# A change to a kernel

A Trainium2 kernel in raw Bass. Each change is traced through the code before it is run; then its result is given, and at the end why.

## The inputs

From the reference program:

~~~python
D_MODEL = 1024
BATCH = 1
SEQ = 1024
DEPTH = 1
DEC_BATCH = 8
DEC_SEQ = 1
PAST_LEN = 2048
PAGE_SIZE = 128
NSA_HEADS = 8
NSA_KV_HEADS = 2
NSA_HPG = NSA_HEADS // NSA_KV_HEADS
HEAD_DIM = 64
CMP_LEN = 32
CMP_STRIDE = 16
CMP_RATIO = CMP_LEN // CMP_STRIDE
CMP_HIDDEN = 256
SEL_BLOCK = 64
SEL_TOPK = 16
WINDOW = 512
Q_BLOCK = 128
SEL_BIG = 1e9
HG_HEADS = 4
HG_DK = 128
HG_DV = 128
HG_CHUNK = 64
REL_BUCKETS = 32
REL_MAX_DIST = 4096
D_FF = ((8 * D_MODEL // 3 + 127) // 128) * 128
CONV_W = 3
DN_ALPHA = (2.0 * DEPTH) ** 0.25
DN_BETA = (8.0 * DEPTH) ** -0.25
LN_EPS = 1e-5
NSA_QW = NSA_HEADS * HEAD_DIM
NSA_KVW = NSA_KV_HEADS * HEAD_DIM
HG_KW = HG_HEADS * HG_DK
HG_VW = HG_HEADS * HG_DV
IN_SIZES = (NSA_QW,) + (NSA_KVW,) * 6 + (3 * NSA_HEADS, HG_KW, HG_KW, HG_VW, HG_VW, 2 * D_MODEL)
D_IN = sum(IN_SIZES)
kernel_name = "nsa_hgrn2_parallel_deepnorm_adaln_step"
~~~

The reference program's inputs, by name, type and shape:

~~~text
x_prompt: float32 [1, 1024, 1024]
x_sample: float32 [8, 1, 1024]
cache_cmp_k: float32 [1, 160, 128, 2, 64]
cache_cmp_v: float32 [1, 160, 128, 2, 64]
cache_sel_k: float32 [1, 160, 128, 2, 64]
cache_sel_v: float32 [1, 160, 128, 2, 64]
cache_win_k: float32 [1, 8, 512, 2, 64]
cache_win_v: float32 [1, 8, 512, 2, 64]
state_hgrn: float32 [1, 8, 4, 128, 128]
state_ffn_conv: float32 [1, 8, 2, 2816]
page_table: int32 [8, 16]
c_prompt: float32 [1, 1024]
c_sample: float32 [8, 1024]
rel_table: float32 [32, 8]
hg_lower_bounds: float32 [2, 512]
w_ada: float32 [1, 1024, 6144]
b_ada: float32 [1, 6144]
w_in: float32 [1, 1024, 5400]
cmp_w1: float32 [1, 2, 2048, 256]
cmp_b1: float32 [1, 2, 256]
cmp_w2: float32 [1, 2, 256, 64]
cmp_b2: float32 [1, 2, 64]
cmp_pe: float32 [1, 2, 32, 64]
w_nsa_o: float32 [1, 512, 1024]
hg_norm_w: float32 [1, 128]
w_hg_o: float32 [1, 512, 1024]
w_out: float32 [1, 1024, 1024]
ln1_g: float32 [1, 1024]
ln1_b: float32 [1, 1024]
w_up: float32 [1, 1024, 2816]
w_gate: float32 [1, 1024, 2816]
conv_w: float32 [1, 3, 2816]
conv_b: float32 [1, 2816]
w_down: float32 [1, 2816, 1024]
ln2_g: float32 [1, 1024]
ln2_b: float32 [1, 1024]
~~~

## The kernel

This version passes the check below. Parts that the changes do not touch are left out, as marked.

~~~python
from contextlib import ExitStack
import math
import numpy as np
import concourse.bass as bass
from concourse import mybir
ALU = mybir.AluOpType
ACT = mybir.ActivationFunctionType
AX = mybir.AxisListType
F32 = mybir.dt.float32
F32R = mybir.dt.float32r
I32 = mybir.dt.int32
U32 = mybir.dt.uint32
P = 128
D = 1024
KD = D // P
L = 1024
NT = L // P
NB = 8
# ... lines 19 to 39 left out
QSCALE = -(HD ** -0.5)
NTAB = BUCKETS + 1
W_TOEP, W_WTOEP = L, WIN + P
R_TOEP, R_WTOEP = W_TOEP + P - 1, W_WTOEP + P - 1
# ... lines 44 to 57 left out
def constants():
    c = {}
    c["c_ident"] = np.eye(P, dtype=np.float32)
    full = np.arange(R_TOEP) - (P - 1)
    win = np.arange(R_WTOEP) - (P - 1)
    c["c_oh_prompt"] = onehot(np.concatenate([buckets(full), np.where(win >= WIN, BUCKETS, buckets(win))]))
# ... lines 64 to 87 left out
def build(nc, a, o):
# ... lines 89 to 100 left out
    def sb(where, name, shape, dt=F32, side=None):
        return where.enter_context(nc.sbuf_tensor(name, shape, dt, side=side))
    with ExitStack() as ctx:
        PS = ctx.enter_context(nc.psum_tensor("PS", [P, 8, 512], F32))
# ... lines 105 to 107 left out
        m["adaT"] = sb(ctx, "adaT", [P, 6 * KD, NB + 1])
# ... lines 109 to 113 left out
        m["x1"] = nc.dram_tensor("x1_rows", [T, D], F32)
# ... lines 115 to 187 left out
class Count:
    def __init__(self, eng, sem, n=0):
        self.eng, self.sem, self.n = eng, sem, n
    def __call__(self, ins):
        self.n += 1
        ins.then_inc(self.sem, 1)
# ... lines 194 to 196 left out
    def then(self, ins):
        self(ins)
        self.wait()
LATE = (4, 5, 6, 7, 8, 9, 10, 11)
def modulation_and_norm(nc, a, o, m, PS, sem):
    ident, adaT, hTh, hTl, epsc, cT, bT, gsum = (m[x] for x in ("ident", "adaT", "hTh", "hTl", "epsc", "cT", "bT", "gsum"))
# ... lines 203 to 211 left out
    with ExitStack() as st:
        def sb(name, shape, dt=F32):
            return st.enter_context(nc.sbuf_tensor(name, shape, dt))
# ... lines 215 to 242 left out
        def _(pe):
# ... lines 244 to 275 left out
            for pair in range(2):
                for n in (2 * pair, 2 * pair + 1):
                    rows_of(n)
                    rows_back(n)
                for k in range(4 * pair, 4 * pair + 4):
# ... lines 281 to 287 left out
        def _(act):
# ... lines 289 to 300 left out
            for pair in range(2):
                row_copy(2 * pair)
                row_copy(2 * pair + 1)
                act.wait_ge(mods_ready, pair + 1)
                for k in range(4 * pair, 4 * pair + 4):
                    n = 2 * k
                    act.wait_ge(xT_done, n + 1)
                    act.activation(hT[:, k, 0:512], PS[:, 2 + n % 4, :], ACT.Identity, bias=adaT[:, k, NB:NB + 1],
                                   scale=sc1[:, k, NB:NB + 1]).then_inc(hT_even, 1)
        @block.vector
        def _(v):
# ... lines 312 to 337 left out
            def mods(pair):
                v.wait_ge(rowT_done, 2 * pair + 2)
                for q, t0 in enumerate((4 * pair, KD + 4 * pair)):
                    own(v.tensor_tensor(adaT[:, t0:t0 + 4, :], PS[:, pair, 36 * q:36 * q + 36].rearrange("p (t n) -> p t n", n=9),
                                        bT[:, t0:t0 + 4, None].to_broadcast([P, 4, 9]), ALU.add))
                own.wait()
                v.tensor_scalar(sc1[:, 4 * pair:4 * pair + 4, :], adaT[:, KD + 4 * pair:KD + 4 * pair + 4, :], 1.0, None, ALU.add)\
                    .then_inc(mods_ready, 1)
                v.wait_ge(mods_ready, pair + 1)
            def high(k, c):
                v.tensor_copy(hTh[:, k, c].bitcast(F32R), hT[:, k, c]).then_inc(hi_done, 1)
            for pair in range(2):
                mods(pair)
                for k in range(4 * pair, 4 * pair + 4):
                    n = 2 * k + 1
                    v.wait_ge(xT_done, n + 1)
                    v.tensor_scalar(hT[:, k, 512:1024], PS[:, 2 + n % 4, :], sc1[:, k, NB:NB + 1], adaT[:, k, NB:NB + 1],
# ... lines 355 to 362 left out
            own.then(v.tensor_tensor(hT[:, :, L:T], hT[:, :, L:T], adaT[:, 0:KD, 0:NB], ALU.add))
# ... lines 364 to 372 left out
class SplitWeights:
    def __init__(self, nc, st, sem, name, width, placed=None):
        if placed is None:
            self.raw = st.enter_context(nc.sbuf_tensor(name + "_raw", [P, 2, 4, width], F32))
            self.hi = st.enter_context(nc.sbuf_tensor(name + "_hi", [P, 2, KD, width], F32))
            self.lo = st.enter_context(nc.sbuf_tensor(name + "_lo", [P, 2, KD, width], F32))
        else:
            self.raw = placed[0]
            self.hi, self.lo = (placed[1][:, :, x, :, :] for x in range(2))
# ... lines 382 to 386 left out
    def high(self, act, u, landed, free=None, cols=256):
        if free is not None:
            act.wait_ge(*free)
        for s in range(2):
            act.wait_ge(self.raw_in[s], landed)
            act.activation(r32(self.hi[:, u % 2, 4 * s:4 * s + 4, 0:cols]), self.raw[:, s, :, 0:cols], ACT.Copy).then_inc(self.hi_done, 1)
    def low(self, pool, u, landed, cols=256):
        for s in range(2):
# ... lines 395 to 397 left out
            pool.tensor_tensor(r32(self.lo[:, u % 2, k, 0:cols]), self.raw[:, s, :, 0:cols], self.hi[:, u % 2, k, 0:cols],
# ... lines 399 to 407 left out
def products(pe, PS, events, weights, mm_done, even_read, odd_read, h_in=()):
# ... lines 409 to 421 left out
def of_w(weights, u, c0, cols):
    return lambda k: (weights.hi[:, u % 2, k, c0:c0 + cols], weights.lo[:, u % 2, k, c0:c0 + cols])
def project_attention(nc, a, o, m, PS, sem):
# ... lines 425 to 428 left out
    with ExitStack() as st:
# ... lines 430 to 444 left out
        KVQ = 3 * (NT + 1)
# ... lines 446 to 497 left out
        def read(eng, e, done):
# ... lines 499 to 501 left out
            if eng is nc.scalar:
                ins = eng.activation(dst[e], src, ACT.Copy, scale=1.0 if e < KVQ else QSCALE)
            elif e < KVQ:
                ins = eng.tensor_copy(dst[e], src)
            else:
                ins = eng.tensor_scalar(dst[e], src, QSCALE, None, ALU.mult)
            ins.then_inc(done, 1)
# ... lines 509 to 536 left out
def compress(nc, a, o, m, PS, sem):
    ident, kcT, vc, kcTp, vcp, Qz, Qd, qT, rowsI = (m[x] for x in ("ident", "kcT", "vc", "kcTp", "vcp", "Qz", "Qd", "qT", "rows"))
    adaT, cT, bT, gsum = (m[x] for x in ("adaT", "cT", "bT", "gsum"))
# ... lines 540 to 542 left out
    for which in range(2):
# ... lines 544 to 554 left out
    (idx_mm, idx_ready, small_mm, pe_ready, hb_ready, q_ready, tr_done, even_read, odd_read, d1_done, d2_done, sum_ready,
     l1_done, m2_read, summed, gelu_done, l2_done, l2_read, dve, sc_done) = (sem("cp_" + x) for x in (
         "idx_mm", "idx_ready", "small_mm", "pe_ready", "hb_ready", "q_ready", "tr_done", "even_read", "odd_read", "d1_done", "d2_done",
         "sum_ready", "l1_done", "m2_read", "summed", "gelu_done", "l2_done", "l2_read", "dve", "sc_done"))
    landed = [16 * (n // RING + 1) for n in range(len(loads))]
    with ExitStack() as st:
        def sb(name, shape, dt=F32):
            return st.enter_context(nc.sbuf_tensor(name, shape, dt))
# ... lines 563 to 565 left out
        X = sb("XT", [P, 2, 3, 8, M3])
# ... lines 567 to 623 left out
        def _(pool):
# ... lines 625 to 650 left out
            for n in range(len(loads)):
                if n + RING < len(loads):
                    pool.wait_ge(tr_done, 4 * (n + 1))
# ... lines 654 to 659 left out
        def chunk_transposes(pe, n):
            pe.wait_ge(raw_in[n % RING], landed[n])
            c = NCP + 1 if loads[n][1] is None else CH
            for q in range(4):
# ... lines 664 to 670 left out
                last.then_inc(tr_done, 1)
# ... lines 672 to 770 left out
        def read_chunks(eng, odd, done):
            for n in range(SEL0):
# ... lines 773 to 777 left out
                for half in range(2):
                    G = 4 * n + 2 * half + odd
                    eng.wait_ge(tr_done, G + 1)
                    for g in range(KV):
                        src = PS[HD * g:HD * g + HD, G % 3, :].rearrange("p (j n) -> p j n", n=P)[:, :, 0:2 * w].rearrange("p j (m x) -> p j x m", x=2)
                        d = X[HD * odd:HD * odd + HD, u % 2, 0:2, 4 * half:4 * half + 4, (2 * i + g) * w:(2 * i + g + 1) * w]
                        ins = copy(eng, odd, d.rearrange("p x j m -> p j x m"), src)
                    ins.then_inc(done, 1)
                yield n
        def read_keys(eng, odd, done):
            for k in range(NB):
# ... lines 789 to 793 left out
                for half in range(2):
                    q = 2 * half + odd
                    eng.wait_ge(tr_done, 4 * n + q + 1)
# ... lines 797 to 827 left out
        def _(v):
# ... lines 829 to 893 left out
            def late(u):
                if u in late_at:
# ... lines 896 to 898 left out
                    v.tensor_tensor(adaT[:, t0:t0 + 4, :], PS[:, 7, 0:36].rearrange("p (t n) -> p t n", n=9),
# ... lines 900 to 920 left out
def decode_attention(nc, a, o, m, PS, sem):
# ... lines 922 to 939 left out
    with ExitStack() as st:
        def sb(name, shape, dt=F32):
            return st.enter_context(nc.sbuf_tensor(name, shape, dt))
# ... lines 943 to 968 left out
        I = sb("imp_group", [R, PAST // SELB])
# ... lines 970 to 1206 left out
def prompt_attention(nc, a, o, m, PS, sem):
# ... lines 1208 to 1226 left out
    (dve, qk_done, scored, exp_done, coef_done, spread_done, tr_done, even_read, odd_read, pv_done,
     o_scaled, o_added, pool_own, c_clear) = (sem("pt_" + x) for x in (
         "dve", "qk_done", "scored", "exp_done", "coef_done", "spread_done", "tr_done",
         "even_read", "odd_read", "pv_done", "o_scaled", "o_added", "pool_own", "c_clear"))
    toep_in, h_in = [sem("pt_toep_in0"), sem("pt_toep_in1")], sem("pt_h_in")
    with ExitStack() as st:
        def sb(name, shape, dt=F32):
            return st.enter_context(nc.sbuf_tensor(name, shape, dt))
# ... lines 1235 to 1263 left out
        def _(pool):
            pool.dma_start(r32(m["hTh"][:, :, :]), r32(m["h_hi_dram"][:, :, :])).then_inc(h_in, 16)
            def add_branches(n):
                j, i = steps[n]
                pool.wait_ge(o_scaled, n + 1)
                pool.tensor_tensor(cT[:, 0, :], cT[:, 0, :], cT[:, 1, :], ALU.add).then_inc(pool_own, 1)
                pool.wait_ge(pool_own, n + 1)
                pool.tensor_tensor(oT[:, j, P * i:P * i + P], cT[:, 0, :], cT[:, 2, :], ALU.add).then_inc(o_added, 1)
            for n in range(NS):
                pool.wait_ge(coef_done, n + 1)
                if n:
                    pool.wait_ge(tr_done, first[KV * n])
# ... lines 1276 to 1282 left out
        def _(pe):
# ... lines 1284 to 1309 left out
            def transposes(n, g):
# ... lines 1311 to 1313 left out
                for G in range(first[KV * n + g], first[KV * n + g + 1]):
# ... lines 1315 to 1329 left out
                    last.then_inc(tr_done, 1)
# ... lines 1331 to 1359 left out
        def copy_groups(eng, n, g, odd, done):
            for G in range(first[KV * n + g], first[KV * n + g + 1]):
# ... lines 1362 to 1364 left out
                eng.wait_ge(tr_done, G + 1)
# ... lines 1366 to 1376 left out
        def _(act):
# ... lines 1378 to 1380 left out
            def full(n, g):
# ... lines 1382 to 1389 left out
            for g in range(KV):
                full(0, g)
            for g in range(KV):
                near(0, g)
            for n in range(NS):
                if n + 1 < NS:
                    for g in range(KV):
                        full(n + 1, g)
# ... lines 1398 to 1404 left out
        def _(v):
# ... lines 1406 to 1411 left out
            def full(n, g):
# ... lines 1413 to 1417 left out
                if n >= 2:
                    v.wait_ge(tr_done, first[KV * (n - 1)])
# ... lines 1420 to 1448 left out
            for g in range(KV):
                full(0, g)
# ... lines 1451 to 1453 left out
            for n in range(NS):
                if n + 1 < NS:
                    for g in range(KV):
                        full(n + 1, g)
# ... lines 1458 to 1574 left out
def hgrn_and_merge(nc, a, o, m, PS, sem, at):
# ... lines 1576 to 1587 left out
    nw_in, sd_done, sd_dec, rec_done, scaled, scaled_dec, tr_done, normed = (sem("hn_" + x) for x in (
        "nw_in", "sd_done", "sd_dec", "rec_done", "scaled", "scaled_dec", "tr_done", "normed"))
# ... lines 1590 to 1595 left out
    with ExitStack() as st:
        E = at("decays", [P, 3, L], 18592)
        X = at("X", [P, 3, L], 30880)
# ... lines 1599 to 1690 left out
        def _(pool):
            for x in range(2):
                pool.memset(att[:, x, :, :], 0.0).then_inc(att_zero, 1)
            for J in range(jobs):
# ... lines 1695 to 1699 left out
                if w < LEV:
                    ins = pool.tensor_tensor(halves(X[:, J % 3], h, w)[0], halves(E[:, J % 3], h, w)[0], halves(k, h, w)[0], ALU.mult)
                elif w == 7:
                    if h >= 2:
                        pool.wait_ge(chunk_done, NT * (h - 1))
                    ins = pool.tensor_tensor(Qb[:, h % 2], E[:, J % 3], q, ALU.mult)
                else:
                    ins = pool.tensor_tensor(X[:, J % 3], E[:, J % 3], k, ALU.mult)
                ins.then_inc(mul_done, 1)
# ... lines 1709 to 1726 left out
        def _(pe):
# ... lines 1728 to 1752 left out
            for h in range(HH + 1):
                for w in range(9):
                    if h < HH:
                        J = 9 * h + w
# ... lines 1757 to 1796 left out
            for e in range(EARLY - 1, len(gates)):
# ... lines 1798 to 1808 left out
                if e in norm_after:
                    n = norm_after.index(e)
                    pe.wait_ge(scaled, 4 * (n // 4 + 1))
# ... lines 1812 to 1817 left out
                    last.then_inc(tr_done, 1)
# ... lines 1819 to 1841 left out
                if e == dec_after:
# ... lines 1843 to 1845 left out
                    last.then_inc(tr_done, 1)
# ... lines 1847 to 1954 left out
        def _(v):
            own = Count(v, dve)
            def diff(J):
# ... lines 1958 to 1961 left out
                if w < LEV:
                    b0, b1 = halves(b, h, w)
# ... lines 1964 to 1966 left out
                    v.tensor_tensor(e1, b1, ref, ALU.subtract).then_inc(diff_done, 1)
# ... lines 1968 to 1978 left out
            def pick(h, w):
                J = 9 * h + w
# ... lines 1981 to 2003 left out
                    v.scalar_tensor_tensor(S[:, c % 2, :], S[:, (c - 1) % 2, :], eend[:, h, c:c + 1], PS[:, 6 + n % 2, 0:DV],
                                           ALU.mult, ALU.add).then_inc(state_done, 1)
            v.tensor_scalar(nref[:, :, :], lf[:, :, 0:L].rearrange("p h (c n) -> p h c n", n=P)[:, :, :, P // 2 - 1], -1.0, None, ALU.mult)\
                .then_inc(nref_ready, 1)
            diff(1)
            multiply(0)
            for J in range(9 * (HH + 1)):
                h, w = divmod(J, 9)
                if J + 2 < jobs and (w + 2) % 9 not in (0, 7):
                    diff(J + 2)
                if J + 1 < jobs and (w + 1) % 9 < LEV:
                    multiply(J + 1)
                if h < HH and 2 <= w < 8:
                    pick(h, w)
                if h and w:
                    state(h - 1, w - 1)
            v.wait_ge(kr_mm, 1)
            v.tensor_copy(kr[:, :, :], PS[0:NB, 6, :].rearrange("p (h k) -> p h k", h=HH)).then_inc(kr_ready, 1)
            v.wait_ge(sd_done, 1)
            v.reciprocal(ss[:, 0:HH * NT], ss[:, 0:HH * NT]).then_inc(rec_done, 1)
            v.wait_ge(rec_done, 1)
            for t in range(NT):
                o3 = iv[:, t, :].rearrange("p (h v) -> p h v", h=HH)
                v.tensor_tensor(o3, o3, ss[:, HH * t:HH * t + HH].unsqueeze(2).to_broadcast([P, HH, DV]), ALU.mult).then_inc(scaled, 1)
            def decay(h):
                v.wait_ge((s_in0, s_in1)[h % 2], 16 * (h // 2 + 1))
                v.tensor_tensor(Sd[:, h % 2], Sd[:, h % 2], fd[:, h, :].unsqueeze(2).to_broadcast([P, NB, DV]), ALU.mult).then_inc(decayed, 1)
            def inputs(h):
                if h:
                    v.wait_ge(outer_done, h)
                v.tensor_tensor(im[:, :, :], iv[0:NB, NT, DV * h:DV * h + DV].unsqueeze(1).to_broadcast([NB, NB, DV]),
                                ident[0:NB, 0:NB].unsqueeze(2).to_broadcast([NB, NB, DV]), ALU.mult).then_inc(i_ready, 1)
            v.wait_ge(nw_in, 16)
            for n in range(8):
                v.wait_ge(tr_done, n + 1)
                d = ohT[:, n % 4, 512 * (n // 4):512 * (n // 4) + 512]
                v.scalar_tensor_tensor(d, PS[:, 6 + n % 2, :], nw[:, 0:1], d, ALU.mult, ALU.mult).then_inc(normed, 1)
                if n == 3:
                    decay(0)
                    inputs(0)
                if n == 5:
                    decay(1)
            for h in range(HH):
                v.wait_ge(decayed, h + 1)
                v.wait_ge(outer_done, h + 1)
                src = PS[:, 6:8, :].rearrange("p x (b v) -> p (x b) v", v=DV)
                v.tensor_tensor(Sd[:, h % 2], Sd[:, h % 2], src, ALU.add).then_inc(new_state, 1)
                if h + 1 < HH:
                    inputs(h + 1)
                v.wait_ge(ov_done, h + 1)
                v.tensor_copy(oc[:, h, :], PS[:, 6, 0:NB]).then_inc(oc_read, 1)
                if h + 2 < HH:
                    decay(h + 2)
            v.wait_ge(sd_dec, 1)
            own.then(v.reciprocal(ss[0:NB, HH * NT:], ss[0:NB, HH * NT:]))
            o3 = iv[0:NB, NT, :].rearrange("p (h v) -> p h v", h=HH)
            v.tensor_tensor(o3, o3, ss[0:NB, HH * NT:].unsqueeze(2).to_broadcast([NB, HH, DV]), ALU.mult).then_inc(scaled_dec, 1)
            v.wait_ge(tr_done, 9)
            d = ohT[:, :, L:T]
            v.scalar_tensor_tensor(d, PS[:, 6, 0:HH * NB].rearrange("p (h b) -> p h b", h=HH), nw[:, 0:1], d, ALU.mult, ALU.mult).then_inc(normed, 1)
            v.wait_ge(normed, 9)
            for n in range(3):
                c = slice(W3 * n, W3 * n + W3)
                for b in range(2):
                    v.wait_ge(o_hi, 2 * n + b + 1)
                    v.tensor_tensor(r32(ol[:, 4 * b:4 * b + 4, c]), branch[b][:, :, c], oh[:, 4 * b:4 * b + 4, c], ALU.subtract)\
                        .then_inc(o_low, 1)
            v.wait_ge(gate_read, len(gates))
            for e, (u, j, n, b) in enumerate(events):
                d = (G1 if b else G)[:, 2 * u + j, W3 * n:W3 * n + W3]
                v.wait_ge(mm_done, e + 1)
                v.tensor_tensor(d, d, PS[:, e % 8, 0:W3], ALU.mult).then_inc(second if b else first, 1)
                if b:
                    g = G[:, 2 * u + j, W3 * n:W3 * n + W3]
                    v.wait_ge(first, e // 2 + 1)
                    v.wait_ge(second, e // 2 + 1)
                    v.tensor_tensor(g, g, d, ALU.add).then_inc(mixed, 1)
def output_projection(nc, a, o, m, PS, sem, low):
    ident, adaT, mix, epsc, x1, h2h, h2l, w_high, w_low = (m[x] for x in ("ident", "adaT", "mix", "epsc", "x1", "h2h", "h2l", "w_high", "w_low"))
    raw, wgh, wgl, cw, oldT = (m[x] for x in ("ff_raw", "ff_wh", "ff_wl", "ff_cw", "ff_old"))
# ... lines 2084 to 2095 stand in the diff
    LO, HI = slice(0, 512), slice(512, D)
    with ExitStack() as st:
        y = low("x1_sb", [P, 3, D], 33024)
        z = low("x1_norm", [P, D], 45312)
        h2 = low("h2_tile", [P, 2, KD, P], 49408)
        gB = low("gate_all", [P, D], 57600)
        gr = low("gate_rows", [NB + 1, D], 61696)
        g1 = low("ln1_g_sb", [P, D], 90624)
        b1 = low("ln1_b_sb", [P, D], 94720)
        scf = low("scale_f1", [P, KD, NB + 1], 140288)
        one = low("prompt_row", [NB + 1, P], 140576)
        st6 = low("stats1", [P, 2, 2, 6], 141088)
        mv = low("mv1", [P, 2, 2], 141184)
        sd = low("sd1", [P, 2], 141216)
        st6b = low("stats2", [P, 2, 2, 6], 141248)
        mvb = low("mv2", [P, 2, 2], 141344)
        sdb = low("sd2", [P, 2], 141376)
        tmp = raw[:, 2, :]
        old, cwR = low("conv_state_rows", [2 * NB, FF], 45312), low("conv_rows", [4 * FT, P], 141408)
        block = st.enter_context(nc.Block())
        def cols(s):
            return slice(P * seq[s], P * seq[s] + rows[s])
        def pair(s):
            return 2 * ((s + 1) % 2)
        def modulated(s):
            return (h2[:, s % 2, :, 0:rows[s]], h2h[:, :, cols(s)], h2l[:, :, cols(s)])
        @block.sync
        def _(sp):
            def load(s):
                t = seq[s]
                if s >= 3:
                    sp.wait_ge(x1_out[s % 3], 16 * (s // 3))
                    sp.wait_ge(norm2_done, s - 2)
                src = a["x_prompt"][0, P * t:P * t + P, :] if t < NT else a["x_sample"][:, 0, :]
                sp.dma_start(y[0:rows[s], s % 3, :], src).then_inc(x_in[s % 3], 16)
            def store(s):
                t = seq[s]
                sp.wait_ge(scaled, s + 1)
                if s == LASTS:
                    sp.wait_ge(high_scaled, 2)
                sp.dma_start(x1[P * t:P * t + rows[s], :], y[0:rows[s], s % 3, :]).then_inc(x1_out[s % 3], 16)
            sp.dma_start(one[:, :], a["c_prompt_row"][:, :]).then_inc(one_in, 16)
            sp.dma_start(old[:, :], a["state_ffn_conv"][0].rearrange("b j f -> (b j) f")).then_inc(k_in, 16)
            sp.dma_start(cwR[0:3 * FT, :], a["conv_w"][0].rearrange("j (f p) -> (j f) p", p=P)).then_inc(k_in, 16)
            sp.dma_start(cwR[3 * FT:4 * FT, :], a["conv_b"][0].rearrange("(f p) -> f p", p=P)).then_inc(k_in, 16)
            for s in range(3):
                load(s)
            sp.dma_start(g1[:, :], a["ln1_g"].to_broadcast([P, D])).then_inc(c_in, 16)
            sp.dma_start(b1[:, :], a["ln1_b"].to_broadcast([P, D])).then_inc(c_in, 16)
            sp.wait_ge(mix_lo, len(seq) + 1)
            for n, (name, f) in enumerate((("w_up", 0), ("w_gate", 0))):
                src = a[name][0].rearrange("(k p) n -> p k n", p=P)[:, :, P * f:P * f + P]
                sp.dma_start(raw[:, n, :].rearrange("p (k n) -> p k n", k=KD), src).then_inc(ff["raw_in"][n], 16)
            for s in range(len(seq)):
                store(s)
                if s + 3 < len(seq):
                    load(s + 3)
            for q in range(3):
                sp.wait_ge(x1_out[q], 16 * 3)
        @block.tensor
        def _(pe):
            for k in range(KD):
                last = pe.transpose(PS[0:NB + 1, 4 + k // 4, P * (k % 4):P * (k % 4) + P], adaT[:, 2 * KD + k, :], ident[:, :])
            last.then_inc(gr_mm, 1)
            def passes(s, k, c):
                (hi, lo), (wh, wl) = (x[:, k, cols(s)] for x in (h2h, h2l)), (x[k][:, c] for x in (w_high, w_low))
                return ((hi, wh), (hi, wl), (lo, wh))
            def half_rows(s, half):
                for k in range(KD):
                    if half == 0 and k % 4 == 0:
                        pe.wait_ge(mix_lo, s + 2 if s else k // 4 + 1)
                    for i, (x_, w_) in enumerate(passes(s, k, slice(512 * half, 512 * half + 512))):
                        last = pe.matmul(PS[:, pair(s) + half, :], r32(x_), r32(w_), start=k + i == 0, stop=k == KD - 1 and i == 2)
                return last
            def decode_rows(s):
                pe.wait_ge(mix_lo, s + 2)
                for k in range(KD):
                    for i in range(3):
                        for q in range(4):
                            x_, w_ = passes(s, k, slice(DQ * q, DQ * q + DQ))[i]
                            last = pe.matmul(PS[32 * q:32 * q + NB, pair(s), 0:DQ], x_, w_, start=k + i == 0, stop=k == KD - 1 and i == 2)
                return last
            def transpose(s):
                r = rows[s]
# ... lines 2180 to 2187 stand in the diff
                last.then_inc(tr_done, 1)
# ... lines 2189 to 2195 stand in the diff
                        last = pe.matmul(PS[:, 2 * kind + n, 0:T // 3], r32(wt[:, kind, k, :]), r32(ht[:, k, hc]), start=k + i == 0, stop=k == KD - 1 and i == 2)
                last.then_inc(ff["mm_done"], 1)
            for s in range(len(seq)):
                if s >= 2:
                    pe.wait_ge(res_done, s - 1)
                if s == DEC:
                    transpose(s - 2)
                    decode_rows(s).then_inc(mm_done, 1)
                    continue
                half_rows(s, 0)
                if s >= 2:
                    transpose(s - 2)
                half_rows(s, 1).then_inc(mm_done, 1)
                if s == 0:
                    pe.wait_ge(one_in, 16)
                    pe.wait_ge(gr_read, 1)
                    for half in range(2):
                        last = pe.matmul(PS[:, 6 + half, :], one[:, :], gr[:, 512 * half:512 * half + 512], start=True, stop=True)
                    last.then_inc(gb_mm, 1)
                    pe.wait_ge(k_in, 16 * 3)
                    pe.transpose(PS[:, 4, 0:4 * FT], cwR[:, :], ident[0:4 * FT, 0:4 * FT])
                    for f in range(FT):
                        last = pe.transpose(PS[:, 5, 2 * NB * f:2 * NB * f + 2 * NB], old[:, P * f:P * f + P], ident[0:2 * NB, 0:2 * NB])
                    last.then_inc(k_mm, 1)
                if s == 1:
                    pe.wait_ge(gb_read, 1)
                    pe.wait_ge(k_read, 2)
            pe.wait_ge(res_done, LASTS)
            first_feed(0, 0)
            transpose(LASTS - 1)
            first_feed(0, 1)
            pe.wait_ge(res_done, LASTS + 1)
            first_feed(1, 0)
            transpose(LASTS)
            first_feed(1, 1)
        @block.scalar
        def _(act):
            def split_high(s, k):
                act.activation(h2h[:, k, cols(s)].bitcast(F32R), mix[:, k, cols(s)], ACT.Copy).then_inc(mix_hi, 1)
            def deviation(s, sd_, mv_, stat, std):
                r, b = rows[s], s % 2
                act.wait_ge(stat, s + 1)
                act.activation(sd_[0:r, b:b + 1], mv_[0:r, b, 1:2], ACT.Sqrt, bias=epsc[0:r, :]).then_inc(std, 1)
            def modulate(s):
# ... lines 2240 to 2253 stand in the diff
                act.wait_ge(ff["raw_in"][kind], 16)
                act.activation(r32(wgh[:, kind, :, :]), raw[:, kind, :].rearrange("p (k n) -> p k n", k=KD), ACT.Copy).then_inc(ff["hi_done"], 1)
            split_high(0, slice(0, 4))
            split_high(0, slice(4, 8))
            for s in range(1, len(seq)):
                split_high(s, slice(0, KD))
            for s in range(len(seq)):
                deviation(s, sd, mv, stat_done, std_done)
                deviation(s, sdb, mvb, stat2_done, std2_done)
                if s >= 1:
                    if s - 1 != DEC:
                        modulate(s - 1)
# ... lines 2266 to 2272 stand in the diff
            def lower(s):
                full, hi, lo = modulated(s)
                pool.wait_ge(h2_hi, s + 1)
                pool.tensor_tensor(lo.bitcast(F32R), full, hi, ALU.subtract).then_inc(h2_lo, 1)
            def feed_low(kind):
                pool.wait_ge(ff["hi_done"], kind + 1)
                pool.wait_ge(ff["raw_in"][kind], 16)
                pool.tensor_tensor(r32(wgl[:, kind, :, :]), raw[:, kind, :].rearrange("p (k n) -> p k n", k=KD), wgh[:, kind, :, :], ALU.subtract)\
                    .then_inc(ff["lo_done"], 1)
            pool.wait_ge(c_in, 32)
            for s in range(len(seq)):
                r = rows[s]
                c = slice(0, D) if s < LASTS else LO
                pool.wait_ge(norm_done, s + 1)
                pool.tensor_tensor(y[0:r, s % 3, c], y[0:r, s % 3, c], g1[0:r, c], ALU.mult).then_inc(pool_own, 1)
                pool.wait_ge(pool_own, s + 1)
                pool.tensor_tensor(y[0:r, s % 3, c], y[0:r, s % 3, c], b1[0:r, c], ALU.add).then_inc(scaled, 1)
                if s >= 1:
                    lower(s - 1)
                if s in (2, 3):
                    feed_low(s - 2)
        @block.vector
        def _(v):
            own = Count(v, dve)
            def split_low(n, s, k):
                v.wait_ge(mix_hi, n + 1)
                v.tensor_tensor(h2l[:, k, cols(s)].bitcast(F32R), mix[:, k, cols(s)], h2h[:, k, cols(s)], ALU.subtract).then_inc(mix_lo, 1)
            split_low(0, 0, slice(0, 4))
            split_low(1, 0, slice(4, 8))
            v.wait_ge(gr_mm, 1)
            v.tensor_copy(gr[:, :], PS[0:NB + 1, 4:6, :].rearrange("p a n -> p (a n)")).then_inc(gr_read, 1)
            own(v.tensor_scalar(scf[:, :, :], adaT[:, 4 * KD:5 * KD, :], 1.0, None, ALU.add))
            for s in range(1, len(seq)):
                split_low(s + 1, s, slice(0, KD))
            v.wait_ge(gb_mm, 1)
            v.tensor_copy(gB[:, :], PS[:, 6:8, :].rearrange("p a n -> p (a n)")).then_inc(gb_read, 1)
            v.wait_ge(mix_lo, len(seq) + 1)
            v.wait_ge(k_mm, 1)
            v.tensor_copy(cw[:, :], PS[:, 4, 0:4 * FT]).then_inc(k_read, 1)
            v.tensor_copy(oldT[:, :, :, :].rearrange("p f b j -> p (f b j)"), PS[:, 5, 0:16 * FT]).then_inc(k_read, 1)
            v.wait_ge(gb_read, 1)
            v.wait_ge(gr_read, 1)
            own.wait()
            def statistics(src, s6, mv_, stat):
                for half in range(2):
                    own(v.bn_stats(s6[:, half, :], src[:, 512 * half:512 * half + 512]))
                own.wait()
                v.bn_aggr(mv_, s6).then_inc(stat, 1)
            def normalize(dst, src, mv_, sd_, std, n):
                v.wait_ge(std, n)
                own.then(v.reciprocal(sd_, sd_))
                return v.tensor_scalar(dst, src, mv_[:, 0:1], sd_, ALU.subtract, ALU.mult)
# ... lines 2325 to 2330 stand in the diff
            for s in range(len(seq)):
                r, b = rows[s], s % 2
                yt, tm = y[0:r, s % 3, :], tmp[0:r, :]
                v.wait_ge(mm_done, s + 1)
                v.wait_ge(x_in[s % 3], 16 * (s // 3 + 1))
                if s == DEC:
                    for q in range(4):
                        v.tensor_copy(tm[:, DQ * q:DQ * q + DQ], PS[32 * q:32 * q + NB, pair(s), 0:DQ]).then_inc(dec_moved, 1)
                    v.wait_ge(dec_moved, 4)
                    v.tensor_tensor(tm, tm, gr[0:NB, :], ALU.mult).then_inc(gated, 1)
                else:
                    v.tensor_tensor(tm, PS[:, pair(s):pair(s) + 2, :].rearrange("p a n -> p (a n)"), gB[:, :], ALU.mult).then_inc(gated, 1)
                v.wait_ge(gated, s + 1)
                v.scalar_tensor_tensor(yt, yt, ALPHA, tm, ALU.mult, ALU.add).then_inc(res_done, 1)
                v.wait_ge(res_done, s + 1)
                statistics(yt, st6[0:r, b], mv[0:r, b], stat_done)
# ... lines 2347 to 2358 stand in the diff
                    v.wait_ge(tr_done, s)
# ... lines 2360 to 2375 stand in the diff
    RAW, GRP, AR = 3, 3, 4
    raw_in, mm_done, hi_done, lo_done = (m["ff_sems"][x] for x in ("raw_in", "mm_done", "hi_done", "lo_done"))
    stored = [sem("fd_stored0"), sem("fd_stored1")]
    x_in, actd_done, dec_done, w_scaled, gate_in, dec_read = (
        sem("fd_" + x) for x in ("x_in", "actd_done", "dec_done", "w_scaled", "gate_in", "dec_read"))
    high_scaled, high_shifted, g2_copied = sem("fd_high_scaled"), sem("fd_high_shifted"), sem("fd_g2_copied")
    LO, HI = slice(0, 512), slice(512, D)
    (c_in, c_mm, c_read, dve, up_read, conv_done, gelu_done, gate_read, act_hi, act_lo, new_read, new_stored,
     acc_read, g2_in, b2_in, stat_done, std_done, rec_done, norm_done, scaled, pool_own, last_read) = (
        sem("fu_" + x) for x in ("c_in", "c_mm", "c_read", "dve", "up_read", "conv_done", "gelu_done", "gate_read",
                                 "act_hi", "act_lo", "new_read", "stored", "acc_read", "g2_in", "b2_in",
                                 "stat_done", "std_done", "rec_done", "norm_done", "scaled", "pool_own", "last_read"))
    up_dram, gate_dram = (a[x][0].rearrange("(k p) n -> p k n", p=P) for x in ("w_up", "w_gate"))
    down_dram = a["w_down"][0].rearrange("(f p) n -> p f n", p=P)
    W3 = T // 3
    TP = tuple((W3 * n, W3) for n in range(3))
    rows = [slice(0, P)] * NT + [slice(64, 64 + NB)]
    tiles = [NT] + list(range(NT))
    units = [("up", 0), ("gate", 0)]
    for f in range(FT):
        units += [("up", f + 1), ("gate", f + 1)] * (f + 1 < FT) + [("down", f)]
    unit = {u: n for n, u in enumerate(units)}
    groups = [list(range(0, (FT - 1) % GRP + 1))]
    while groups[-1][-1] < FT - 1:
        groups.append(list(range(groups[-1][-1] + 1, groups[-1][-1] + 1 + GRP)))
    group_of = {f: g for g, fs in enumerate(groups) for f in fs}
    NG = len(groups)
    order = []
    for f in range(FT):
        order += [("up", f), ("gate", f)]
        if f == 0:
            order.append(("gates", 0))
        if f:
            order.append(("dec", f - 1))
        if f % 4 == 3 or f == FT - 1:
            order.append(("new", f))
        if f and group_of[f - 1] != group_of[f]:
            order.append(("down", group_of[f - 1]))
    order += [("last", 0), ("dec", FT - 1), ("down", NG - 1)]
    pieces = {"up": 3, "gate": 3, "new": 1, "last": 1, "gates": 2, "dec": 0, "down": 2 * NT}
    BANKS, DQ = 7, 256
    before = [("up", 0, 0), ("up", 0, 1), ("gate", 0, 0), ("gate", 0, 1)]
    outputs = before + [(kind, x, n) for kind, x in order for n in range(pieces[kind]) if (kind, x, n) not in before]
    at = {out: e for e, out in enumerate(outputs)}
    with ExitStack() as st:
        def sb(name, shape, dt=F32):
            return st.enter_context(nc.sbuf_tensor(name, shape, dt))
        raw, wgh, wgl, cw, oldT = (m[x] for x in ("ff_raw", "ff_wh", "ff_wl", "ff_cw", "ff_old"))
        y = low("y_sum", [P, NT + 1, D], 0)
        wdh, wdl = low("w_down_hi", [P, GRP, D], 36864), low("w_down_lo", [P, GRP, D], 49152)
        acth, actl = low("act_hi", [P, AR, T], 61440), low("act_lo", [P, AR, T], 77952)
        gB = low("gate_prompt_f", [P, D], 94464)
        upl = low("up_last", [P, 2, FT], 98560)
        st6 = low("stats3", [P, 2, 2, 6], 98752)
        mv, sd, nb = low("mv3", [P, 2, 2], 98848), low("sd3", [P, 2], 98880), low("minus_mean", [P, 2], 98912)
        upd = low("up_dec", [P, FT, NB], 129408)
        actd = low("act_dec", [P, FT, NB], 130112)
        up = low("up_sb", [P, L + 2], 130816)
        cv = low("conv_sb", [P, T], 134944)
        wds = low("w_down_scaled", [P, D], 139072)
        gr, newR = y[0:NB + 1, NT, :], y[32:32 + NB, NT, 0:4 * P]
        lastR = up[0:2 * FT, 0:P]
        one = low("prompt_row_f", [NB + 1, P], 77952 + 4 * T * (AR - 1))
        DR = slice(64, 64 + NB)
        drow, grow, ydec = cv[DR, 0:D], up[DR, 0:D], y[DR, NT, :]
        g2, b2 = raw[:, unit["gate", FT - 1] % RAW, :], raw[:, unit["down", FT - 2] % RAW, :]
        block = st.enter_context(nc.Block())
        def r(ap):
            return ap.bitcast(F32R)
        def store_new(sp, f, n):
            sp.wait_ge(new_read, n + 1)
            c = P * (f - f % 4)
            sp.dma_start(o["ffn_conv_s"][0, :, 1, c:P * (f + 1)], newR[:, 0:P * (f + 1) - c]).then_inc(new_stored, 16)
        def raw_free(eng, n):
            kind, f = units[n]
            if kind == "down":
                eng.wait_ge(w_scaled, f + 1)
                eng.wait_ge(dec_done, f + 1)
            else:
                eng.wait_ge(lo_done, n + 1)
        @block.sync
        def _(sp):
# ... lines 2458 to 2483 left out
            for n, t in enumerate(tiles):
                sp.wait_ge(scaled, n + 1)
# ... lines 2486 to 2495 left out
        def _(pe):
            for k in range(KD):
                last = pe.transpose(PS[0:NB + 1, 6 + k // 4, P * (k % 4):P * (k % 4) + P], adaT[:, 5 * KD + k, :], ident[:, :])
# ... lines 2499 to 2584 left out
        def _(act):
# ... lines 2586 to 2622 left out
            act.activation(PS[:, BANKS, :], g2[:, HI], ACT.Copy).then_inc(g2_copied, 1)
            for n, t in enumerate(tiles):
# ... lines 2625 to 2628 left out
                act.activation(y[q, t, :], y[q, t, :], ACT.Identity, bias=nb[q, b:b + 1], scale=sd[q, b:b + 1]).then_inc(norm_done, 1)
        @block.gpsimd
        def _(pool):
# ... lines 2632 to 2659 left out
            for n, t in enumerate(tiles):
                q = rows[t]
                if n:
                    pool.wait_ge(scaled, n)
# ... lines 2664 to 2666 left out
                pool.wait_ge(norm_done, n + 1)
                pool.tensor_tensor(y[q, t, LO], y[q, t, LO], g2[q, LO], ALU.mult).then_inc(pool_own, 1)
                pool.wait_ge(pool_own, n + 1)
                if t < NT - 1 or t == NT:
                    pool.wait_ge(high_scaled, n + 1)
                    pool.tensor_tensor(y[q, t, :], y[q, t, :], b2[q, :], ALU.add).then_inc(scaled, 1)
                else:
                    pool.tensor_tensor(y[q, t, LO], y[q, t, LO], b2[q, LO], ALU.add).then_inc(scaled, 1)
        @block.vector
        def _(v):
# ... lines 2677 to 2742 left out
            def scale_high(n, t):
                q = rows[t]
                v.wait_ge(norm_done, n + 1)
                v.tensor_tensor(y[q, t, HI], y[q, t, HI], PS[q, BANKS, :], ALU.mult).then_inc(high_scaled, 1)
            def normalize(n, t):
# ... lines 2748 to 2750 left out
                if n >= 2:
                    v.wait_ge(norm_done, n - 1)
# ... lines 2753 to 2782 left out
            v.wait_ge(high_scaled, NT + 1)
            v.wait_ge(b2_in, 16)
            v.tensor_tensor(y[:, NT - 1, HI], y[:, NT - 1, HI], b2[:, HI], ALU.add).then_inc(high_shifted, 1)
# ... lines 2786 to 2806 left out
~~~

## The check

Each version is built for the chip and then run in the instruction-level simulator with its race detector on. The run must end, and the outputs must be finite and agree with the reference within bounds. A version can fail by a data race, a semaphore race, a deadlock, NaN or inf, wrong values, a read of memory that it has not written, or a refusal by the build. The simulator fills memory that was never written with NaN and refuses most reads of bytes that still belong to an earlier tile.

## Change 1, to the kernel above

~~~diff
--- before.py
+++ after.py
@@ -2084,12 +2084,12 @@
     ff = m["ff_sems"]
     x_in, x1_out = ([sem(f"op_{x}{i}") for i in range(3)] for x in ("x_in", "x1_out"))
     (one_in, c_in, k_in, gr_mm, gr_read, gb_mm, gb_read, k_mm, k_read, mix_hi, mix_lo, mm_done, dec_moved, gated, res_done, dve, stat_done, std_done,
-     norm_done, scaled, half_own, high_scaled, stat2_done, std2_done, norm2_done, tr_done, h2_done, h2_half, h2_hi, h2_lo, low_last, pool_own) = (
+     norm_done, scaled, half_own, high_scaled, stat2_done, std2_done, norm2_done, tr_done, h2_done, h2_hi, h2_lo, low_last, pool_own) = (
         sem("op_" + x) for x in (
             "one_in", "c_in", "k_in", "gr_mm", "gr_read", "gb_mm", "gb_read", "k_mm", "k_read", "mix_hi", "mix_lo", "mm_done", "dec_moved", "gated",
             "res_done", "dve", "stat_done", "std_done", "norm_done", "scaled", "half_own", "high_scaled", "stat2_done", "std2_done", "norm2_done",
-            "tr_done", "h2_done", "h2_half", "h2_hi", "h2_lo", "low_last", "pool_own"))
-    seq = [0, 1, 2, 3, NT, 4, 5, 6, 7]
+            "tr_done", "h2_done", "h2_hi", "h2_lo", "low_last", "pool_own"))
+    seq = [0, 1, 2, 3, 4, 5, 6, 7, NT]
     DEC, LASTS = seq.index(NT), len(seq) - 1
     rows = [P if t < NT else NB for t in seq]
     DQ = D // 4
@@ -2180,8 +2180,6 @@
                 pe.wait_ge(norm2_done, s + 1)
                 if s >= 2:
                     pe.wait_ge(h2_done, s - 1)
-                    if s - 2 == LASTS:
-                        pe.wait_ge(h2_half, 1)
                 for k in range(KD):
                     out = PS[:, 4 + pair(s) + k // 4, P * (k % 4):P * (k % 4) + r] if s != DEC else PS[:, 4 + pair(s), NB * k:NB * k + NB]
                     last = pe.transpose(out, z[0:r, P * k:P * k + P], ident[0:r, 0:r])
@@ -2189,7 +2187,7 @@
             def first_feed(kind, n):
                 if n == 0:
                     pe.wait_ge(ff["lo_done"], kind + 1)
-                pe.wait_ge(h2_lo, (3, 7)[n])
+                pe.wait_ge(h2_lo, (3, 6)[n])
                 for k in range(KD):
                     hc = slice(T // 3 * n, T // 3 * n + T // 3)
                     for i, (wt, ht) in enumerate(((wgh, h2h), (wgh, h2l), (wgl, h2h))):
@@ -2240,14 +2238,12 @@
                 act.wait_ge(tr_done, s + 1)
                 if s >= 2:
                     act.wait_ge(h2_lo, s - 1)
-                for k in range(KD if s < LASTS else KD // 2):
+                for k in range(KD):
                     ins = act.activation(h2[:, s % 2, k, :], PS[:, 4 + pair(s) + k // 4, P * (k % 4):P * (k % 4) + P], ACT.Identity,
                                          bias=adaT[:, 3 * KD + k, NB:NB + 1], scale=scf[:, k, NB:NB + 1])
                 ins.then_inc(h2_done, 1)
             def high(s):
                 act.wait_ge(h2_done, s + 1)
-                if s == LASTS:
-                    act.wait_ge(h2_half, 1)
                 full, hi, lo = modulated(s)
                 act.activation(hi.bitcast(F32R), full, ACT.Copy).then_inc(h2_hi, 1)
             def feed_high(kind):
@@ -2266,7 +2262,6 @@
                     high(s - 1)
                 if s in (2, 3):
                     feed_high(s - 2)
-            modulate(LASTS)
             high(LASTS)
         @block.gpsimd
         def _(pool):
@@ -2325,6 +2320,7 @@
             def modulate_decode():
                 v.wait_ge(tr_done, DEC + 1)
                 v.wait_ge(h2_lo, DEC - 1)
+                v.wait_ge(h2_done, DEC)
                 d = h2[:, DEC % 2, :, 0:NB]
                 own.then(v.tensor_tensor(d, PS[:, 4 + pair(DEC), 0:NB * KD].rearrange("p (k n) -> p k n", n=NB), scf[:, :, 0:NB], ALU.mult))
                 v.tensor_tensor(d, d, adaT[:, 3 * KD:4 * KD, 0:NB], ALU.add).then_inc(h2_done, 1)
@@ -2347,12 +2343,10 @@
                 normalize(yt, yt, mv[0:r, b], sd[0:r, b:b + 1], std_done, s + 1).then_inc(norm_done, 1)
                 if s == LASTS:
                     v.wait_ge(norm_done, s + 1)
-                    v.tensor_tensor(yt[:, HI], yt[:, HI], g1[:, HI], ALU.mult).then_inc(high_scaled, 1)
+                    v.tensor_tensor(yt[:, HI], yt[:, HI], g1[0:r, HI], ALU.mult).then_inc(high_scaled, 1)
                     v.wait_ge(high_scaled, 1)
-                    v.tensor_tensor(yt[:, HI], yt[:, HI], b1[:, HI], ALU.add).then_inc(high_scaled, 1)
+                    v.tensor_tensor(yt[:, HI], yt[:, HI], b1[0:r, HI], ALU.add).then_inc(high_scaled, 1)
                     v.wait_ge(high_scaled, 2)
-                if s - 1 == DEC:
-                    modulate_decode()
                 v.wait_ge(scaled, s + 1)
                 statistics(yt, st6b[0:r, b], mvb[0:r, b], stat2_done)
                 if s:
@@ -2360,16 +2354,10 @@
                 else:
                     v.wait_ge(k_mm, 1)
                 normalize(z[0:r, :], yt, mvb[0:r, b], sdb[0:r, b:b + 1], std2_done, s + 1).then_inc(norm2_done, 1)
-            s = LASTS
-            v.wait_ge(tr_done, s + 1)
-            v.wait_ge(h2_lo, s - 1)
-            for k in range(KD // 2, KD):
-                ins = v.tensor_scalar(h2[:, s % 2, k, :], PS[:, 4 + pair(s) + k // 4, P * (k % 4):P * (k % 4) + P], scf[:, k, NB:NB + 1],
-                                      adaT[:, 3 * KD + k, NB:NB + 1], ALU.mult, ALU.add)
-            ins.then_inc(h2_half, 1)
-            full, hi, lo = modulated(s)
-            v.wait_ge(h2_hi, s + 1)
-            v.wait_ge(h2_half, 1)
+            modulate_decode()
+            full, hi, lo = modulated(LASTS)
+            v.wait_ge(h2_hi, LASTS + 1)
+            v.wait_ge(h2_done, LASTS + 1)
             v.tensor_tensor(lo.bitcast(F32R), full, hi, ALU.subtract).then_inc(low_last, 1)
 def ffn(nc, a, o, m, PS, sem, low):
     ident, adaT, epsc, x1, h2h, h2l = (m[x] for x in ("ident", "adaT", "epsc", "x1", "h2h", "h2l"))
~~~

### Trace

1. Hunks in order.
 - Semaphore `h2_half` leaves both tuples. `seq` moves NT from index 4 to 8, so DEC = LASTS = 8 and `rows[8]` = 8.
 - `transpose` drops an `h2_half` wait.
 - `first_feed` waits `h2_lo` for (3, 6) rather than (3, 7).
 - `modulate` always covers all KD blocks.
 - `high` drops its `h2_half` wait.
 - `modulate(LASTS)` after the scalar loop goes.
 - `modulate_decode` gains `v.wait_ge(h2_done, DEC)`.
 - The high-half scaling takes `g1[0:r, HI]` and `b1[0:r, HI]`.
 - The in-loop `modulate_decode` goes. The vector tail calls it once and then subtracts for the decode tile, with `low_last`.

2. Are the names consistent? Both lists lose exactly `h2_half`, in the same position. Its printed uses (transpose, high, the vector tail) are all deleted. `LO`, `HI` and `half_own` remain. This closes.

3. Loads and stores. For s=8, `load` waits `x1_out[2]` at 32 (stores of s=2 and s=5) and `norm2_done` at 6, so tile 5's last read of slot 2 is over. It writes `y[0:8, 2, :]` from `x_sample`. `store(8)` waits `scaled` 9 and `high_scaled` 2. Each slot still receives three stores, so the tail waits of 48 are met.

4. Tensor main loop. s=8 waits `res_done` 7, runs `transpose(6)`, then `decode_rows(8)` in bank `pair(8)` = 2, the same bank as with the old index 4. Banks 2 and 3 last held s=6, whose product read precedes `res_done` 7. `mix_lo` needs 10: two increments for s=0 plus eight make 10. `transpose(6)` uses banks 6 and 7 after `h2_done` 5, so `modulate(4)` has read them. Closed.

5. Tensor tail. `res_done` 8 frees banks 0 and 1 (`pair(7)` = 0), then `first_feed(0, 0)` writes bank 0. `transpose(7)` writes banks 4 and 5 after `norm2_done` 8 and `h2_done` 6, the latter covering `modulate(5)`. `first_feed(0, 1)` writes bank 1. `res_done` 9 follows the vector reads of bank 2, then bank 2 is fed. `transpose(8)` waits `norm2_done` 9 and `h2_done` 7, so `modulate(6)` has left bank 6. Then bank 3 is fed. The PSUM page makes same-bank, same-quadrant access by two engines a collision; scalar on banks 4 and 5 for `modulate(7)` beside tensor on bank 6 avoids it.

6. Is 6 enough in `first_feed`? T = 1032, so the second chunk is columns 344 to 687, touching tiles 2 to 5. Tile 5 is now s=5, and `h2_lo` 6 means `lower(0)` to `lower(5)`. The old 7 was for tile 5 at s=6. Chunk one (0 to 343) needs tiles 0 to 2: 3. Later writes of `h2h` and `h2l` for s=6, 7, 8 start at column 768, clear of these reads. The count is right.

7. Scalar. At s=1 it runs `modulate(0)`, `high(0)`; at s=4 `modulate(3)`, `high(3)`; at s=8 both deviations, then `modulate(7)`, `high(7)`. The guard `s - 1 != DEC` is always true now. After the loop, `high(8)` waits `h2_done` 9. The scalar engine therefore contributes exactly eight increments and vector one. `modulate(7)` waits `tr_done` 8 and `h2_lo` 6, so slot 1 is free of s=5.

8. Could vector's increment of `h2_done` satisfy another engine's earlier count? `modulate_decode` waits `h2_done` at 8 before its first instruction, and that requires all eight scalar increments. Waits for 1 to 8 are thus met by scalar alone, and 9 by the sum. Tensor's highest wait is 7. No alternative increment can meet a wait.

9. Decode buffer reuse. `h2[:, 0]` was s=6's slot. `h2_lo` at DEC-1 = 7 means `lower(6)` is done, which itself waited `h2_hi` 7, so `high(6)` is done too. The two writes have `own.then` between them, supplying the wait the vector page demands for a same-engine read-after-write. PSUM is bank 6, `NB * KD` = 64 columns, written by `transpose(8)`'s DEC form under `tr_done` 9. Shapes [P, 8, 8] agree with `scf[:, :, 0:NB]`.

10. Final subtraction. `modulated(8)` gives `h2[:, 0, :, 0:8]` and columns 1024 to 1031 of `h2h`, `h2l`. `h2_hi` 9 comes from `high(8)`, and `h2_done` 9 covers the full values. Decode matmuls read those columns earlier; `mm_done` 9 leads through residual, norm2 and transpose to this write. Pool's `lower` runs only to s=7, so nothing else writes them. All operands are SBUF and start at partition 0.

11. Is there a cycle at the end? Vector at s=8 needs `mm_done` 9, issued before the tensor tail. It needs `std_done` 9 and `std2_done` 9 from deviations placed before `modulate(7)`, and `tr_done` 8 before overwriting `z`. `transpose(7)` depends on `lo_done` 1, `h2_lo` 3, `norm2_done` 8 and `h2_done` 6, all earlier. `norm2_done` 9 then releases `transpose(8)`; `first_feed(0, 1)` before it needs only `lower(5)`, in pool's s=6 trip. `modulate(7)` does not wait on vector's tail. `modulate_decode` then runs, then `high(8)`, then the subtraction. No loop.

12. High-half scaling with eight rows: `yt` is [0:8], so `g1[0:r, HI]` matches. Vector has no own `c_in` wait; its earlier `v.wait_ge(scaled, 8)` follows pool's `c_in` 32, which covers both tables. Pool takes LO at s=8 and vector HI, disjoint columns. Statistics wait `scaled` 9 after `high_scaled` 2.

13. Vector decode residual: four `tensor_copy` from quadrants of bank 2 after `mm_done` 9, `dec_moved` 4, then `gated` 9. `tm` was last read by s=7's residual, covered by `res_done` 8. Pieces are finite and written before use.

14. Weighing. The riskiest new access is `modulate_decode` writing `h2[:, 0, :, 0:8]` and adding the ninth `h2_done`; `v.wait_ge(h2_lo, DEC - 1)` and `v.wait_ge(h2_done, DEC)` close it. Columns, banks and counts all agree with the new order. Unprinted feed-forward lines run in a later block and index tiles by position, not by `seq`. The forecast is that the version passes.

Verdict before the run: it passes the check (chance of passing: 92 in 100).

### Result

The version passed the check. It also gave the right result on a Trainium2 chip.

## Why change 1 passed

A near version failed with a semaphore race:

~~~text
SemaphoreRace: Activation (I-15481) waits for semaphore $144 op_h2_done >= 8, which can be met by Activation (I-15479) (incremented it to 8) and also by DVE (I-15809) (incremented it to 9): on hardware the wait may pass after either.
~~~

From that version to this one:

~~~diff
--- before.py
+++ after.py
@@ -2321,4 +2321,5 @@
                 v.wait_ge(tr_done, DEC + 1)
                 v.wait_ge(h2_lo, DEC - 1)
+                v.wait_ge(h2_done, DEC)
                 d = h2[:, DEC % 2, :, 0:NB]
                 own.then(v.tensor_tensor(d, PS[:, 4 + pair(DEC), 0:NB * KD].rearrange("p (k n) -> p k n", n=NB), scf[:, :, 0:NB], ALU.mult))
~~~

The easiest place to break is `h2_done`, which two engines increment. With NT last in `seq`, `modulate(0)` to `modulate(7)` on the scalar engine give eight increments and `modulate_decode` on the vector engine gives the ninth.

The scalar `high(7)` waits `h2_done` for 8 and must see the end of `modulate(7)`. The decode path's other waits do not order it after `modulate(7)`. `tr_done` 9 comes from `transpose(8)`, which waits `h2_done` only for 7, and `h2_lo` 7 reaches back only to `lower(6)`. So the vector increment could arrive while `modulate(7)` is still running.

The near version had exactly that gap. Its message names an Activation wait for `op_h2_done >= 8`, I-15481, met by Activation I-15479 or by DVE I-15809. These are likely `high(7)`, `modulate(7)` and `modulate_decode`. The rule behind the message is that an increment which a wait did not count, and by which the wait could be met in place of one that it counted, must be ordered after that wait or after the increments that the wait counted.

`v.wait_ge(h2_done, DEC)`, with DEC = 8, holds the vector engine until all eight scalar increments exist, so the ninth can stand in for none of them. The two versions differ only in that line. The run on the chip gave the right result.

The trace in hindsight. Step 8 decided it: it names the very pair in the near version's message and the wait that separates them.

Step 10 is false in "nothing else writes them": `split_high` and `split_low` for s=8 wrote `h2h` and `h2l` columns 1024 to 1031 earlier, and `high(8)` writes `h2h` there before the final subtraction. All are ordered before it, so the conclusion stands.

Step 14's "index tiles by position" rests partly on left-out feed-forward lines. The pass, and the right result on the chip, settle that doubt for these inputs.

The recounted waits (`mix_lo` 10, `h2_lo` 3 and 6, `h2_done` 5, 6, 7 and 9) and the banks of `pair(6)`, `pair(7)` and `pair(8)` agree with the code.

To carry over. When reordering work moves one engine's increment to the end of a semaphore that another engine also increments, check for each lower wait that the last increment is ordered after that wait or after the increments that it counts, so that the wait cannot be met by it in their place.
